# A change to a kernel

A Trainium2 kernel in raw Bass. Each change is traced through the code before it is run; then its result is given, and at the end why.

## The inputs

From the reference program:

~~~python
D_MODEL = 1024
BATCH = 1
SEQ = 256
DEPTH = 1
CTX_LEN = 256
GRID_W = 64
EPS = 1e-6
N_MOD = 6
GDN_HEADS = 8
GDN_HEAD_DIM = 128
GDN_WIDTH = GDN_HEADS * GDN_HEAD_DIM
GDN_CHUNK = 64
CONV_SIZE = 3
GLA_HEADS = 4
GLA_KEY_DIM = D_MODEL // 2
GLA_VALUE_DIM = D_MODEL
GLA_DK = GLA_KEY_DIM // GLA_HEADS
GLA_DV = GLA_VALUE_DIM // GLA_HEADS
GLA_GATE_RANK = 16
GLA_GATE_NORMALIZER = 16.0
GLA_CHUNK = 64
N_EXPERTS = 32
TOP_K = 4
D_EXPERT = D_MODEL
SWIGLU_LIMIT = 7.0
SWIGLU_ALPHA = 1.702
MOE_BLOCK = 128
IN_SPLITS = (GDN_WIDTH, GDN_WIDTH, GDN_WIDTH, GDN_WIDTH, 2 * GDN_HEADS, 2 * GDN_HEADS,
             GLA_KEY_DIM, GLA_KEY_DIM, GLA_VALUE_DIM, GLA_VALUE_DIM, 2 * GLA_GATE_RANK, 2 * D_MODEL)
D_IN = 4 * GDN_WIDTH + 4 * GDN_HEADS + 2 * GLA_KEY_DIM + 2 * GLA_VALUE_DIM + 2 * GLA_GATE_RANK + 2 * D_MODEL
F32 = jnp.float32
_first_inputs = first_inputs
_narrow_inputs = first_inputs
D_MIX = D_MODEL
N_HEADS_A = 8
HEAD_DIM_A = 64
Q_BLOCK = 128
N_HEADS_B = 8
def setup_inputs(seed=0):
    out = dict(first_inputs(seed))
    for name, value in second_inputs(seed + 1).items():
        if name != "x":
            out[name + "_2"] = value
    return out
def setup_inputs(seed=0):
    import zlib
    import numpy as np
    out = dict(_drawn_inputs(seed))
    spreads = {}
    factors = {'q_lat_norm_2': 4.714, 'conv_b_2': 6.953}
    for name, (base, spread) in spreads.items():
        noise = np.random.default_rng([zlib.crc32(name.encode()), seed]).standard_normal(out[name].shape)
        drawn = base * np.exp(spread * noise) if base else spread * noise
        out[name] = __import__('jax').numpy.asarray(drawn.astype(out[name].dtype))
    for name, factor in factors.items():
        out[name] = (out[name] * factor).astype(out[name].dtype)
    return out
~~~

## The kernel

This version passes the check below. Parts that the changes do not touch are left out, as marked.

~~~python
import math
from contextlib import ExitStack
import numpy as np
import concourse.bass as bass
from concourse import mybir
P = 128
D = 1024
KT = D // P
L = 256
NTILE = 2 * L // P
EPS = 1e-6
NMOD = 6
# ... lines 13 to 18 left out
NE = 32
TOPK = 4
EXPERT_RING = 8
EXPERT_UNITS = 12
GU_UNITS = KT // 2
SLOTS = 64
LIMIT = 7.0
ALPHA = 1.702
UNIT = 256
# ... lines 28 to 47 left out
class Scope:
# ... lines 49 to 58 left out
    def sb(self, name, shape, dt=F32):
        return self.ctx.enter_context(self.nc.sbuf_tensor(self.stage + name, shape, dt))
# ... lines 61 to 65 left out
    def sems(self, name, n):
        return [self.sem(f"{name}{i}") for i in range(n)]
# ... lines 68 to 76 left out
class Filler:
    def __init__(self, s, A, S):
        self.A, self.S = A, S
        self.w = s.sb("fill_w", [P, 2, KT, P])
        self.lent, self.w2 = None, None
        self.o = s.sb("fill_out", [P, 2, 2 * L])
        self.landed, self.stored = s.sems("fill_in", 6), s.sems("fill_stored", 2)
# ... lines 84 to 91 left out
    def load(self, sp, f):
        if f >= FILL:
            return
        before = self.earlier(f)
        if before:
            sp.wait_ge(self.done, before[-1] + 1)
        sp.dma_start(self.buffer(f), self.A.w_fill[f]).then_inc(self.landed[self.home[f]], 16)
    def ready(self, pe, f):
        pe.wait_ge(self.landed[self.home[f]], 16 * (len(self.earlier(f)) + 1))
# ... lines 101 to 131 left out
def mix_in_stage(nc, A, C, S):
    NU = NMOD * D // 512
    HEAD = 4
    NPJ = 12
    NQ = 4
    with Scope(nc, "mix_in_") as s:
        wm = s.sb("wm", [P, HEAD - 1, KT, 512])
        ring = s.sb("pj_ring", [P, 2, KT, UNIT])
# ... lines 140 to 151 left out
        gcol = s.sb("gate_col", [32, 2])
# ... lines 153 to 160 left out
        first = S.pkv[:, 8:16, :]
        junk = S.pq[:].rearrange("p a b -> p (a b)")[:, 0:D]
# ... lines 163 to 165 left out
        s_cc, s_c, s_z, s_const, s_x, s_gb, s_w, s_w2 = (s.sem("cond_in"), s.sem("cond_silu"), s.sem("cond_zero"), s.sem("tables_in"),
                                                         s.sem("x_in"), s.sem("gate_bias_in"), s.sems("mod_first_in", HEAD),
                                                         s.sems("mod_later_in", 2))
        s_full, s_free = s.sems("pm_full", 2), s.sems("pm_free", 2)
        s_col, s_ss, s_rv, s_rs, s_xn = s.sem("columns"), s.sem("squares"), s.sem("mean_square"), s.sem("rstd"), s.sem("xn")
        s_tr, s_xt, s_ab, s_ht, s_hc = s.sem("x_turned"), s.sem("x_copied"), s.sem("affine"), s.sem("hT_latent"), s.sem("hT_context")
        s_pw, s_pf, s_pe, s_k = s.sems("pj_in", 2), s.sems("pj_full", 2), s.sems("pj_copied", 2), s.sem("taps")
# ... lines 173 to 198 left out
        PER = [16 if latent(n) else 20 for n in range(NPJ)]
        TAPS_DONE = [sum(PER[:n + 1]) for n in range(NPJ)]
        with nc.Block() as block:
            @block.sync
            def _(sp):
                def unit(n):
# ... lines 205 to 207 left out
                    sp.dma_start(ring[:, z], A.w_in_units[unit_at(n)]).then_inc(s_pw[z], 16)
# ... lines 209 to 212 left out
                def leading(n):
                    sp.dma_start(wm[:, n] if n < HEAD - 1 else first, A.w_mod_units[n]).then_inc(s_w[n], 16)
# ... lines 215 to 228 left out
                sp.dma_start(gcol[:], A.gate_cols).then_inc(s_gi, 16)
# ... lines 230 to 232 left out
                sp.dma_start(S.g1, A.b_mod[:, 2 * D:3 * D].to_broadcast([P, D])).then_inc(s_gb, 16)
                sp.dma_start(S.g2, A.b_mod[:, 5 * D:6 * D].to_broadcast([P, D])).then_inc(s_gb, 16)
# ... lines 235 to 249 left out
                for h in range(1, HB):
                    sp.dma_start(S.lr[32 * h:32 * h + 32, :], S.lr[0:32, :]).then_inc(s_o, 16)
# ... lines 252 to 267 left out
            def _(act):
# ... lines 269 to 294 left out
                act.wait_ge(s_z, 1)
                act.activation(ccolp[:, :, 0:2], ccol[:], ACT.Silu).then_inc(s_c, 1)
                act.wait_ge(s_x, 16)
                for n, t in enumerate((2, 3, 0, 1)):
                    act.activation(junk, xc[:, t, :], ACT.Square, accum_out=ss[:, t:t + 1]).then_inc(s_ss, 1)
# ... lines 300 to 323 left out
                act.activation(al[:], gcol[:, 0:1], ACT.Exp).then_inc(s_a, 1)
                act.wait_ge(s_sp, 1)
                act.activation(nx[:], small[64:96, :], ACT.Copy).then_inc(s_sx, 1)
                act.activation(S.lr[0:32, :], small[96:128, :], ACT.Copy).then_inc(s_sx, 1)
# ... lines 328 to 483 left out
            def _(v):
                link = Chain(v, s_v)
                done = {"taps": 0}
                def convolve(n):
# ... lines 488 to 490 left out
                    for dr, dc in TAPS:
                        for j in range(2):
                            t = 2 * unit_at(n) + j
                            out = S.pq[:, t, :] if image_only else S.pkv[:, t - 8, :]
                            for image in ((True,) if image_only or dr else (True, False)):
# ... lines 496 to 503 left out
                                r0, r1 = max(0, -dr), min(nr, nr - dr)
                                c0, c1 = max(0, -dc), min(width, width - dc)
# ... lines 506 to 513 left out
                v.memset(ccolp[:], 0.0).then_inc(s_z, 1)
                v.memset(C.eps[:], EPS)
                v.wait_ge(s_const, 80)
                v.tensor_copy(selb[:], sel[:, 0:1].to_broadcast([P, P])).then_inc(s_sel, 1)
                v.wait_ge(s_ss, NTILE)
                v.tensor_scalar(ss[:], ss[:], 1.0 / D, EPS, ALU.mult, ALU.add).then_inc(s_rv, 1)
# ... lines 520 to 620 left out
def delta_scan_stage(nc, A, C, S):
# ... lines 622 to 627 left out
    PAIRS = (((0, 1), (2, 3)), ((3, 2), (1, 0)))
# ... lines 629 to 655 left out
    RING = 6
    TURN = {u: (i % RING, i // RING) for i, u in enumerate(USES)}
    assert len(TURN) == len(USES)
    with Scope(nc, "delta_scan_") as s:
# ... lines 660 to 670 left out
        S.fill.lent = st[:].rearrange("p a h n -> p (a h n)").rearrange("p (z k n) -> p z k n", z=2, k=KT)
# ... lines 672 to 687 left out
        full, free = s.sems("bank_full", RING), s.sems("bank_free", RING)
        F0, F1 = FILL_AT["delta_scan"]
        s_in, s_row = s.sem("tables_in"), s.sems("rows_in", 2)
        s_sqk, s_sqq = s.sem("k_squared"), s.sem("q_squared")
        s_ln, s_rtk, s_rtq, s_nk, s_nq = (s.sem(n) for n in ("logs", "k_roots", "q_roots", "k_normed", "q_normed"))
        s_mk, s_dm = s.sems("mask_added", 2), s.sems("decay_done", 2)
        s_x0, s_z = s.sem("x_start"), s.sem("tl_zeroed")
        s_bs, s_bl, s_sub, s_xs = s.sems("m_stored", 2), s.sem("m_in"), s.sems("column", 2), s.sems("x_stored", 2)
        s_x1, s_x2, s_x3 = s.sems("x_first_in", 2), s.sems("x_second_in", 2), s.sems("x_rest_in", 2)
        s_qr, s_qe, s_qg, s_eg, s_s = s.sems("q_rows_in", 2), s.sems("q_decay", 2), s.sems("qg_done", 2), s.sem("end_decay"), s.sem("state_done")
# ... lines 698 to 736 left out
        with nc.Block() as block:
            @block.sync
            def _(sp):
                sp.dma_start(strict[:], A.tri_masks).then_inc(s_in, 16)
                for d in d2:
                    sp.dma_start(tt[d][:].rearrange("p t h n -> p (t h n)"),
                                 A.decay_rows[d].rearrange("t h n -> (t h n)").rearrange("(o x) -> o x", o=1)
                                 .to_broadcast([P, TH * P])).then_inc(s_row[d], 16)
                sp.dma_start(egl[:].rearrange("p h d t -> p (h d t)"), A.decay_ends.to_broadcast([P, HA * 2 * NTILE])).then_inc(s_in, 16)
# ... lines 746 to 773 left out
                for d in d2:
                    copied(sp, ("y6", d, NTILE - 1))
                    sp.dma_start(qg[d].rearrange("p t h n -> p (t h n)"),
                                 A.decay_rows[d, 2:4].rearrange("t h n -> (t h n)").rearrange("(o x) -> o x", o=1)
                                 .to_broadcast([P, 2 * HA * P])).then_inc(s_qr[d], 16)
# ... lines 779 to 886 left out
            def _(v):
# ... lines 888 to 920 left out
                m.then_inc(s_z, 1)
                v.wait_ge(s_bl, 32)
                v.wait_ge(s_x0, 2)
                for n in range(BLK - 1):
                    for d in d2:
# ... lines 926 to 931 left out
                        v.scalar_tensor_tensor(o, xx[d][:, c, j:j + 1].to_broadcast([P, cn, ik]), beta[:, d, j:j + 1],
                                               bm[d][:, j:j + 1, i].to_broadcast([P, cn, ik]), ALU.mult, ALU.mult).then_inc(s_sub[d], 1)
# ... lines 934 to 999 left out
            def _(pe):
# ... lines 1001 to 1041 left out
                pe.wait_ge(s_z, 1)
# ... lines 1043 to 1141 left out
def linear_attention_stage(nc, A, C, S):
# ... lines 1143 to 1145 left out
    NH = HB
# ... lines 1147 to 1149 left out
    fills = S.fill
# ... lines 1151 to 1158 left out
    RING = 6
    TURN = {u: (i % RING, i // RING) for i, u in enumerate(USES)}
    with Scope(nc, "linear_") as s:
# ... lines 1162 to 1178 left out
        halves = lambda b: [b[:].rearrange("p h n -> p (h n)")[:, 1024 * i:1024 * (i + 1)].rearrange("p (h n) -> p h n", h=NH)
# ... lines 1180 to 1188 left out
        full, free = s.sems("bank_full", RING), s.sems("bank_free", RING)
        s_in, s_tab, s_x = s.sem("gate_w_in"), s.sem("tables_in"), s.sem("projections_in")
        s_z, s_w, s_ln, s_l, s_gt, s_gc, s_rest, s_gl = (s.sems(n, 2) for n in (
            "z_biased", "exp_abs", "softplus", "log_gate", "tile_sums", "chunk_sums", "exponent", "end_decay"))
        s_ex, s_m = s.sems("exped", 2), s.sems("scaled", 2)
# ... lines 1194 to 1212 left out
        with nc.Block() as block:
# ... lines 1214 to 1238 left out
            def _(pe):
                fill = lambda f: fills.multiply(pe, f, fbank[f % 2])
                def gate(d, h):
                    q = slice(32 * h, 32 * h + 32)
                    take(pe, ("z", d, h))
                    pe.matmul(flat(("z", d, h)), wg[q, d, :], S.lr[q, :], start=True, stop=True).then_inc(fullsem(("z", d, h)), 1)
# ... lines 1245 to 1264 left out
                for d in d2:
                    pe.wait_ge(s_m[d], 2)
# ... lines 1267 to 1284 left out
                for d in d2:
                    for c, (kk, qq) in enumerate(((ka[d], qa[d]), (kc[d], qc[d]))):
                        pe.wait_ge(s_m[d], 4 + 2 * c)
# ... lines 1288 to 1313 left out
            def _(act):
                copy_fill = lambda f: fills.copy(act, f, fbank[f % 2])
# ... lines 1316 to 1351 left out
                for d in d2:
                    act.wait_ge(s_rest[d], 1)
                    act.wait_ge(s_m[d], 1)
                    act.activation(z[d][:], w[d][:], ACT.Exp, scale=IG).then_inc(s_ex[d], 1)
                    copy_fill(F0 + 8 + d)
                for d in d2:
# ... lines 1358 to 1360 left out
                    act.wait_ge(s_m[d], 2)
# ... lines 1362 to 1365 left out
                for d in d2:
                    act.wait_ge(s_rest[d], 3)
                    act.wait_ge(s_m[d], 3)
                    exp_of(d, 0, gc[d][:], IG)
                    act.wait_ge(s_m[d], 4)
# ... lines 1371 to 1380 left out
            def _(v):
                def less(dst, src, at_, n, flip):
                    c = src.rearrange("p h (c n) -> p h c n", n=n)
                    o = dst.rearrange("p h (c n) -> p h c n", n=n)
                    r = c[:, :, :, at_:at_ + 1].to_broadcast(list(c.shape))
# ... lines 1386 to 1396 left out
                def times(d, dst, e, x, sc, n):
                    v.wait_ge(s_ex[d], n)
                    v.scalar_tensor_tensor(dst, e, sc, x, ALU.mult, ALU.mult).then_inc(s_m[d], 1)
# ... lines 1400 to 1418 left out
                for d in d2:
                    v.wait_ge(s_ln[d], 1)
                    v.scalar_tensor_tensor(z[d][:], z[d][:], 0.0, w[d][:], ALU.min, ALU.subtract).then_inc(s_l[d], 1)
                    v.wait_ge(s_l[d], 1)
# ... lines 1423 to 1459 left out
def merge_route_stage(nc, A, C, S):
    with Scope(nc, "merge_") as s:
        block_of = lambda n: S.ring[:, n:n + 4, :].rearrange("p a b -> p (a b)")
        pz = block_of(0).rearrange("p (c n) -> p c n", n=L)
        w, s_w = [block_of(4 + 4 * n).rearrange("p (k n) -> p k n", k=KT) for n in range(2)], s.sems("branch_weights_in", 2)
# ... lines 1465 to 1467 left out
        y, junk = ra, rb.rearrange("p h n -> p (h n)")
# ... lines 1469 to 1482 left out
        (s_in, s_pz, s_wo, s_x, s_sq, s_ss, s_v, s_rt, s_sil, s_ya, s_pa, s_t, s_y, s_z, s_xs, s_rs, s_tr, s_h, s_xt, s_xta, s_ln, s_sqb, s_pb) = (
            s.sem(n) for n in ("in", "branch_gates_in", "wo_in", "x_in", "squared", "sums", "chain", "rooted", "silu", "gated",
                               "branch", "mixed", "y_done", "out_done", "x_squares", "rstd_done", "turned", "h_done",
# ... lines 1486 to 1488 left out
        s_rw, s_tab, s_wa, s_rb, s_br, s_l, s_e, s_p, s_r, s_m = (s.sem(n) for n in (
# ... lines 1490 to 1494 left out
        with nc.Block() as block:
            @block.sync
            def _(sp):
# ... lines 1498 to 1514 left out
                sp.dma_start(br[:], A.b_router.to_broadcast([P, NE])).then_inc(s_rw, 16)
                sp.dma_start(tri, A.before_mask).then_inc(s_tab, 16)
                sp.dma_start(iota[:], A.iota[:, 0:NE]).then_inc(s_tab, 16)
                sp.dma_start(S.slot[:], A.iota[:, 0:SLOTS]).then_inc(s_tab, 16)
                sp.dma_start(S.shift[:], A.pass_start).then_inc(s_tab, 16)
# ... lines 1520 to 1541 stand in the diff
                g.tensor_tensor(sq[:], S.oa[:], S.oa[:], ALU.mult).then_inc(s_sq, 1)
                for b in (S.wgt, S.mask, S.pos, S.posp):
                    g.memset(b[:], 0.0).then_inc(s_m, 1)
                g.memset(oneb[:], 1.0).then_inc(s_m, 1)
                g.wait_ge(s_tab, 128)
                g.tensor_copy(trib[:], tri).then_inc(s_m, 1)
            @block.scalar
            def _(act):
# ... lines 1550 to 1552 left out
                for n, (r, first, width) in enumerate(((ra, 0, P), (rb, 4, 2 * P))):
                    act.wait_ge(s_ss, n + 1)
                    for b in range(4 if n == 0 else 2):
                        m = act.activation(r[:, 2 * b:2 * b + 2, :], bank[first + b][:], ACT.Ln, bias=C.eps[:],
# ... lines 1557 to 1572 left out
                def square(src, c):
                    act.activation(junk[:, 0:src.shape[1]], src, ACT.Square, accum_out=ss[:, c:c + 1]).then_inc(s_xs, 1)
# ... lines 1575 to 1582 left out
                act.wait_ge(s_z, 2)
                square(S.x[:, 0, :], 0)
                act.activation(rstd[:, 0:1], ss[:, 0:1], ACT.Sqrt, scale=1.0 / D, bias=C.eps[:]).then_inc(s_rs, 1)
                turned(0, 1)
                act.wait_ge(s_z, 3)
                square(S.x[:, 1, 0:512], 1)
                turned(1, 0)
                act.wait_ge(s_z, 4)
                square(S.x[:, 1, 512:D], 2)
                act.wait_ge(s_re, 1)
                act.activation(rstd[:, 1:2], ss[:, 2:3], ACT.Sqrt, scale=1.0 / D, bias=rest[:]).then_inc(s_rs, 1)
# ... lines 1594 to 1603 left out
            def _(pe):
# ... lines 1605 to 1621 left out
                for n, src in enumerate((S.oa, S.ob)):
# ... lines 1623 to 1650 left out
                def turn(t, h):
                    pe.wait_ge(s_z, 2 * t + h + 1)
# ... lines 1653 to 1657 left out
                def logits(t, h):
# ... lines 1659 to 1664 left out
                    if h:
                        m.then_inc(s_l, 1)
# ... lines 1667 to 1679 left out
                pe.wait_ge(s_m, 6)
# ... lines 1681 to 1687 left out
            def _(v):
# ... lines 1689 to 1693 left out
                link(v.scalar_tensor_tensor(S.oa[:], S.oa[:], gain[:, 0:1], ra[:], ALU.mult, ALU.mult))
                v.tensor_tensor(S.oa[:], S.oa[:], pz[:, 0:HA, :], ALU.mult).then_inc(s_ya, 1)
# ... lines 1696 to 1722 left out
                def update(t, h):
                    c = slice(512 * h, 512 * h + 512)
                    v.wait_ge(s_t, 2 * t + h + 1)
                    link(v.tensor_tensor(S.xn[:, t, c], bank[2 * t + h][:].rearrange("p a n -> p (a n)"),
                                         S.g1[:, c], ALU.mult))
                    v.tensor_tensor(S.x[:, t, c], S.x[:, t, c], S.xn[:, t, c], ALU.add).then_inc(s_z, 1)
# ... lines 1729 to 1733 left out
                def best(t):
                    v.wait_ge(s_l, t + 1)
# ... lines 1736 to 1744 left out
                v.tensor_scalar(rest[:], ss[:, 1:2], 1.0 / D, EPS, ALU.mult, ALU.add).then_inc(s_re, 1)
                v.wait_ge(s_m, 4)
# ... lines 1747 to 1757 left out
                route(v.tensor_tensor(one[:], iota[:].rearrange("p (a b n) -> p a b n", a=1, b=1).to_broadcast([P, 2, TOPK, NE]),
                                      idf[:, :, 0:TOPK].rearrange("p t (r o) -> p t r o", o=1).to_broadcast([P, 2, TOPK, NE]),
# ... lines 1760 to 1765 left out
                route(v.tensor_tensor(one[:], one[:], ex[:].rearrange("p t (r o) -> p t r o", o=1)
                                      .to_broadcast([P, 2, TOPK, NE]), ALU.mult))
# ... lines 1768 to 1774 left out
def load_expert_unit(sp, A, S, pair, u, z):
    dst = S.unit[z]
    if u < 2 * GU_UNITS:
        e, n = pair * 2 + u // GU_UNITS, u % GU_UNITS
        src = A.w_gu_units[bass.ds(e, 1), n].rearrange("e p n -> (e p) n")
# ... lines 1780 to 1785 stand in the diff
    PAIRS = NE // 2
    F = D
    bsel = s.sb("bsel", [3 * NE, 2, 2 * SLOTS], BF16)
    iota, shift, pick, bparts = S.slot, S.shift, S.pick, S.bparts
    picked = S.oa[:].rearrange("p h n -> p (h n)")
    sel, selw = (picked[:, 256 * n:256 * (n + 1)].rearrange("p (t j n) -> p t j n", t=2, j=2) for n in range(2))
    spare = S.h2T.rearrange("p k n -> p (k n)")
    xT = S.work[:, 0:KT * P].rearrange("p (k n) -> p k n", k=KT)
# ... lines 1794 to 1798 left out
    gb, lb, tb, yb = flat[0:2], flat[2:4], bank[4:6], flat[6:8]
    xb = [b.rearrange("p (k n) -> p k n", k=4) for b in (gb[0], lb[0])]
    landed, unit = S.landed, S.unit
    (s_used, s_sel, s_gx, s_xT, s_selw, s_pt, s_put, s_glu, s_lin, s_sig, s_hid, s_tr, s_trc,
# ... lines 1803 to 1806 left out
    def up_done(it, j):
        return it * PER + (RING + (j + 1) * GU_UNITS)
    def down_done(it):
        return it * PER + (RING + PER)
    def passes(eng, body):
# ... lines 1812 to 1814 left out
                known.append(eng.value_load(S.count[0:1, 0:1], min_val=0, max_val=L))
        body(0, ask)
        with eng.If(known[0] > SLOTS):
            with eng.Fori(1, L // SLOTS) as p:
                with eng.If(known[0] > p * SLOTS):
# ... lines 1820 to 1836 stand in the diff
        body(0)
        with sp.If(count > SLOTS):
            with sp.Fori(1, L // SLOTS) as p:
                with sp.If(count > p * SLOTS):
                    body(p)
    def gpsimd(g):
        g.sem_inc(s_used, RING)
        g.sem_inc(s_ac, 4)
        g.sem_inc(s_pt, 1)
        def body(p, ask):
            ask()
            with g.Fori(0, PAIRS) as i:
                it = p * PAIRS + i
                g.wait_ge(s_used, it * PER + (RING - GU_UNITS))
                for j in range(2):
                    m = g.tensor_copy(bsel[:, 0, j * SLOTS:(j + 1) * SLOTS],
                                      pick[:, bass.ds(i * 2 + j, 1)].to_broadcast([3 * NE, SLOTS]))
                m.then_inc(s_bs, 1)
                g.wait_ge(s_used, it * PER + RING)
                for j in range(2):
                    m = g.tensor_copy(bsel[:, 1, j * SLOTS:(j + 1) * SLOTS],
                                      pick[:, bass.ds(i * 2 + NE + j, 1)].to_broadcast([3 * NE, SLOTS]))
                m.then_inc(s_bd, 1)
            g.wait_ge(s_last, p * 4 + 4)
            g.sem_inc(s_ended, 1)
        passes(g, body)
    def vector(v):
# ... lines 1864 to 1876 left out
        def scaled(it):
            v.wait_ge(s_used, down_done(it))
            for h in range(2):
                v.tensor_tensor(ysb[:, h, :], yb[h], S.g2[:, 512 * h:512 * h + 512], ALU.mult).then_inc(s_yc, 1)
        def add(it, q, done=s_ac):
# ... lines 1882 to 1884 left out
        def hidden(it, j, between=lambda q: None):
            v.wait_ge(s_used, up_done(it, j))
            if j == 1:
                v.wait_ge(s_hid, it * 2 + 1)
            v.tensor_scalar(glu, gb[j], LIMIT, None, ALU.min).then_inc(s_glu, 1)
            v.tensor_scalar(lin, lb[j], LIMIT, -LIMIT, ALU.min, ALU.max).then_inc(s_lin, 1)
# ... lines 1891 to 1900 left out
        def body(p, ask):
# ... lines 1902 to 1904 left out
            first = p * PAIRS
            picks(0)
            weights(0, first)
            v.wait_ge(s_gx, first + 1)
            for k in range(KT // 2, KT):
                m = v.tensor_scalar(xT[:, k, :], xb[k // 4][:, k % 4, :], S.a2[:, k:k + 1], S.b2[:, k:k + 1],
                                    ALU.mult, ALU.add)
            m.then_inc(s_xv, 1)
            hidden(first, 0)
            hidden(first, 1)
            with v.Fori(0, PAIRS - 1) as i:
                it = p * PAIRS + i
# ... lines 1917 to 1923 left out
            scaled(first + (PAIRS - 1))
            for q in range(4):
                add(first + (PAIRS - 1), q, s_last)
            v.wait_ge(s_last, p * 4 + 4)
            v.sem_inc(s_ac, 4)
        passes(v, body)
    def scalar(act):
        def take(n, blocks=KT):
            act.wait_ge(s_gx, n + 1)
            for k in range(blocks):
                m = act.activation(xT[:, k, :], xb[k // 4][:, k % 4, :], ACT.Identity,
# ... lines 1935 to 1948 left out
        def body(p, ask):
            first = p * PAIRS
            take(first, KT // 2)
            gates(first)
            with act.Fori(0, PAIRS - 1) as i:
                it = p * PAIRS + i
# ... lines 1955 to 1957 left out
            middle(first + (PAIRS - 1), False)
        passes(act, body)
    def tensor(pe):
        halves = (slice(0, SLOTS), slice(SLOTS, P))
        def gather():
            for k in range(KT):
                for t in range(2):
                    m = pe.matmul(xb[k // 4][:, k % 4, :], S.xn[:, t, k * P:(k + 1) * P],
# ... lines 1966 to 1975 stand in the diff
                x = slice(j * SLOTS, (j + 1) * SLOTS)
                for b, c0 in ((gb[j], 0), (lb[j], F)):
                    for h in range(2):
                        pe.matmul(b[halves[h], :], bsel[:, 0, x], bparts[:, c0 + 512 * h:c0 + 512 * h + 512],
# ... lines 1980 to 1992 stand in the diff
        def spread(it, added):
            pe.wait_ge(s_put, it + 1)
            for q in range(4):
                t, h = q // 2, q % 2
# ... lines 1997 to 2004 left out
        def middle(it, odd, more):
# ... lines 2006 to 2020 left out
            for h in range(2):
                for j in range(2):
                    pe.matmul(yb[h][halves[j], :], bsel[:, 1, j * SLOTS:(j + 1) * SLOTS],
                              bparts[:, 2 * F + 512 * h:2 * F + 512 * h + 512], start=True, stop=False)
            pe.wait_ge(s_trc, it * 2 + 2)
            for n in range(4):
                u = 2 * GU_UNITS + n
                z = slot(u, odd)
                pe.wait_ge(landed[z], arrived(it, u, odd))
                for a in range(2):
                    f = 2 * n + a
                    c, hh = f % 4, f // 4
                    for h in range(2):
                        for j in range(2):
                            r0 = (2 * j + a) * F + 512 * h
                            m = pe.matmul(yb[h][halves[j], :], hidT[j][:, c, hh * SLOTS:(hh + 1) * SLOTS],
                                          unit[z][:, r0:r0 + 512], start=False, stop=(f == 7))
                m.then_inc(s_used, 1)
        def body(p, ask):
            first = p * PAIRS
# ... lines 2041 to 2047 stand in the diff
                ups(it + 1, 1)
                spread(it, added_before(it))
                middle(it + 1, 1, True)
                ups(it + 2, 0)
                spread(it + 1, added_before(it + 1))
            ask()
            middle(first + (PAIRS - 2), 0, True)
            ups(first + (PAIRS - 1), 1)
            spread(first + (PAIRS - 2), added_before(first + (PAIRS - 2)))
            middle(first + (PAIRS - 1), 1, False)
            spread(first + (PAIRS - 1), lambda n: (s_last, p * 4 + n))
            pe.wait_ge(s_last, p * 4 + 2)
            pe.sem_inc(s_ended, 1)
# ... lines 2061 to 2070 left out
class Cut:
    def __init__(self, flat):
        self.flat, self.at = flat, 0
    def __call__(self, *shape):
        n = math.prod(shape)
        part = self.flat[:, self.at:self.at + n]
        self.at += n
        names = "abcd"[:len(shape)]
        if len(shape) == 1:
            return part
        return part.rearrange(f"p ({' '.join(names)}) -> p {' '.join(names)}", **dict(zip(names[1:], shape[1:])))
def second_layer_programs(A, C, S, s, bank, out):
# ... lines 2083 to 2085 left out
    ring = Cut(S.ring[:].rearrange("p a n -> p (a n)"))
    wi = ring(3, KT, 512)
    proj = ring(2, IN2)
    bias = ring(H2, 2, L)
    first = ring.at
    qz, ka = ring(H2, L), ring(H2 // 2, L)
    wu = bias.rearrange("p h t n -> p (h t n)").rearrange("p (z k n) -> p z k n", z=2, k=KT)
    wd = ring.flat[:, first:first + 2 * D].rearrange("p (z n) -> p z n", z=2)
    late = Cut(wi.rearrange("p a k n -> p (a k n)"))
    wo, qb, kb = late(KT, D), late(H2, L)[0:HQ], late(H2, L)[0:HQ]
    last = Cut(wi.rearrange("p a k n -> p (a k n)"))
    last.at = KT * D
    cv, ge, ac, zo = last(2, 2, L), last(2, L), last(2, L), last(2, D)
# ... lines 2099 to 2106 left out
    part = Cut(S.tail[:, 0, :])(2, 2, 512)
    kc = Cut(S.xn[:].rearrange("p a n -> p (a n)"))(2, H2, HQ)
    yo = S.xn
    half = Cut(S.oa[:].rearrange("p k n -> p (k n)"))
    vb, gpost = half(2, H2, HD), half(D)
    gf = S.fill.o[:].rearrange("p a n -> p (a n)")
    sc = Cut(gf)(2, 2, L)
# ... lines 2114 to 2120 stand in the diff
    rr = s.sb("rr", [P, 2])
    rope = s.sb("rope", [P, 2, 2, ROPE // 2])
    t1, t2 = s.sb("t1", [P, H2, ROPE // 2]), s.sb("t2", [P, H2, ROPE // 2])
    r1 = s.sb("r1", [P, 4, ROPE // 2])
    mx, rs = s.sb("mx", [P, 2, 2]), s.sb("rs", [P, 2, 2, H2])
# ... lines 2126 to 2128 left out
    pu, py, pt = [bank[n][:].rearrange("p (r a) n -> p r (a n)", r=2) for n in (2, 3)], (0, 1, 6, 7), (4, 5)
    s_w = s.sems("w_in", 3)
    u_in, d_in = s.sems("up_in", 2), s.sems("down_in", 2)
    d_free = s.sems("down_used", 2)
    up, conv, gel, hidden = s.sems("up_done", 2), s.sems("conv_done", 2), s.sems("gelu_done", 2), s.sems("hid_done", 2)
# ... lines 2134 to 2136 left out
    (s_gc, s_gf, s_up, s_bias, s_wo, s_z, s_m, s_gg, s_t, s_ha, s_hd, s_p, s_c, s_sq, s_rt, s_n, s_xd, s_rr) = (s.sem(n) for n in (
# ... lines 2138 to 2144 left out
            "scores", "biased", "negmax", "exped", "turned", "turned_copied", "o_done", "recip", "y_done", "y_squares",
            "y_roots", "y_turned", "y_copied", "first_part", "out_done", "joined", "out_squares", "out_roots",
            "out_norms"))
    STEPS = [(a, t, c) for a in range(2) for t in range(2) for c in range(H2 // 2)]
# ... lines 2149 to 2161 stand in the diff
        sp.dma_start(wuq, A.w_uq.rearrange("(k p) n -> p k n", p=P)).then_inc(s_up, 16)
        sp.dma_start(wukv, A.w_ukv.rearrange("(k p) n -> p k n", p=P)).then_inc(s_up, 16)
        sp.wait_ge(s_p, 2)
        block_in(3)
# ... lines 2166 to 2168 left out
        sp.dma_start(gpost, A.norm_mix_post.to_broadcast([P, D])).then_inc(s_wo, 16)
# ... lines 2170 to 2173 left out
        sp.dma_start(gpost2, A.norm_ffn_post.to_broadcast([P, D])).then_inc(s_g2, 16)
# ... lines 2175 to 2197 left out
    def tensor(pe):
# ... lines 2199 to 2226 left out
        for t in range(2):
            if t:
                pe.wait_ge(s_z, 1)
# ... lines 2230 to 2363 left out
        def ups(z, landed):
            pe.wait_ge(u_in[z], landed)
            for g in range(2):
                for k in range(KT):
                    m = pe.matmul(pu[z][:, g, :], wu[:, z, k, g * P:(g + 1) * P], hT2[:, k, :],
                                  start=(k == 0), stop=(k == KT - 1))
            m.then_inc(up[z], 1)
# ... lines 2371 to 2387 left out
        with pe.Fori(0, FT // 2 - 1) as i:
            for z in range(2):
                downs(z, i + 1)
                ups(z, i * 16 + 32)
# ... lines 2392 to 2398 left out
    def scalar(act):
        def square(src, c):
            act.activation(junk[:, 0:src.shape[1]], src, ACT.Square, accum_out=stat[:, c:c + 1]).then_inc(s_sq, 1)
# ... lines 2402 to 2417 left out
        act.wait_ge(s_z, 1)
# ... lines 2419 to 2465 left out
        for n, (a, t, c) in enumerate(STEPS):
# ... lines 2467 to 2477 left out
            if n in (10, 14):
                if n == 10:
                    act.wait_ge(s_sq, 8)
                    act.sem_inc(s_ys, 1)
# ... lines 2482 to 2493 left out
        def root_of(src, c, ready, n, sem):
            act.wait_ge(*ready)
            act.activation(junk[:], src, ACT.Square, accum_out=stat[:, c:c + 1]).then_inc(s_ys, 1)
            act.wait_ge(s_ys, n)
            act.activation(rstd[:, c:c + 1], stat[:, c:c + 1], ACT.Sqrt, scale=1.0 / D, bias=C.eps[:]).then_inc(sem, 1)
# ... lines 2499 to 2527 left out
    def vector(v):
# ... lines 2529 to 2536 left out
        v.sem_inc(s_z, 1)
        v.wait_ge(s_gc, 16)
        v.tensor_tensor(gg[:], gcol[:, 0:KT], gcol[:, 2 * KT + 5:], ALU.mult).then_inc(s_gg, 1)
# ... lines 2540 to 2543 left out
        norm(v.tensor_scalar(stat[:, 0:2], stat[:, 0:2], 1.0 / D, EPS, ALU.mult, ALU.add))
        norm(v.reciprocal(stat[:, 0:2], stat[:, 0:2]))
        v.wait_ge(s_gf, 16)
        v.wait_ge(s_rt, 1)
        for t in range(2):
            v.scalar_tensor_tensor(X[:, t, :], S.x[:, t, :], rstd[:, t:t + 1], gf, ALU.mult, ALU.mult).then_inc(s_xd, 1)
        v.wait_ge(s_sq, 4)
        norm(v.tensor_scalar(stat[:, 10:12], stat[:, 10:12], 1.0 / D, EPS, ALU.mult, ALU.add))
# ... lines 2552 to 2558 left out
        for k in range(5):
            v.wait_ge(s_lt, min(5, k // 2 * 2 + 2))
            v.tensor_scalar(cT[:, k, :], flat(k // 2)[:, (k % 2) * L:(k % 2 + 1) * L],
                            gcol[:, KT + k:KT + k + 1], None, ALU.mult).then_inc(s_ct, 1)
# ... lines 2563 to 2612 left out
        def gain(a, t, b):
            v.wait_ge(s_yt, 2 * a + t + 1)
            for k in range(4):
                kk = 4 * a + k
                m = v.tensor_scalar(yT[:, kk, t * P:(t + 1) * P], b[:, k, :], gcol[:, KT + 5 + kk:KT + 6 + kk], None,
# ... lines 2618 to 2648 left out
        def join(t, h):
            v.wait_ge(s_f, 2 * t + h + 1)
            v.wait_ge(s_po, (3, 7)[t] + h)
            v.scalar_tensor_tensor(yo[:, t, 512 * h:512 * h + 512], flat((4, 2)[t] + h),
                                   rstd[:, 7 + 2 * t:8 + 2 * t], part[:, t, h, :], ALU.mult, ALU.add).then_inc(s_yo, 1)
# ... lines 2654 to 2680 left out
        with v.Fori(0, FT // 2) as i:
            for z in range(2):
# ... lines 2683 to 2697 left out
                v.sem_inc(conv[z], 1)
# ... lines 2699 to 2744 left out
def build(nc, A, out):
    with Scope(nc) as s:
        C, S = Bag(), Bag()
# ... lines 2748 to 2750 left out
        S.a2, S.b2 = s.sb("a2", [P, KT]), s.sb("b2", [P, KT])
        S.g = s.sb("gates", [P, 2, D])
        S.g1, S.g2 = S.g[:, 0, :], S.g[:, 1, :]
        with Scope(nc) as mix:
            S.hT = mix.sb("hT", [P, KT, 2 * L])
            S.lr = mix.sb("lr", [P, 2 * L])
            S.oa = mix.sb("oa", [P, HA, L])
            S.fill = Filler(mix, A, S)
# ... lines 2759 to 2763 left out
            S.ob = mix.sb("ob", [P, HB * 2, L])
            linear_attention_stage(nc, A, C, S)
            S.x = S.ob[:].rearrange("p (a b) n -> p a (b n)", a=2)
            S.xn = S.fill.w[:].rearrange("p a k n -> p a (k n)")
# ... lines 2768 to 2777 stand in the diff
            S.bparts = mix.sb("bias_parts", [3 * NE, 3 * D], BF16)
            S.work = S.hT[:].rearrange("p k n -> p (k n)")
            merge_route_stage(nc, A, C, S)
            experts_and_second_layer(nc, A, C, S, out)
def layouts(x):
# ... lines 2783 to 2785 left out
    W = 4 * D
    cuts = np.cumsum([0, D, D, D, D, 16, 16, 512, 512, D, D, 32, 2 * D])
    part = lambda i: w_in[:, cuts[i]:cuts[i + 1]]
    cols = np.concatenate([part(0), part(1), part(2)], axis=1)
    tiles = lambda w: w.reshape(KT, P, -1, P).transpose(2, 1, 0, 3)
    whole = tiles(np.concatenate([part(7), part(8)], axis=1))
    latent = tiles(np.concatenate([part(6), part(3), part(9), part(11)], axis=1))
    a = {
        "xall": f(np.concatenate([x["ctx"][0], x["x"][0]], axis=0).reshape(NTILE, P, D)),
# ... lines 2795 to 2802 left out
        "w_small": f(np.concatenate([part(5), part(4), part(10)], axis=1).reshape(KT, P, 64).transpose(1, 0, 2)),
# ... lines 2804 to 2807 left out
        "w_gu_units": f(x["w_gu"][0].reshape(NE, 4, 2, P, 2 * D).transpose(0, 1, 3, 2, 4).reshape(NE, 4, P, 4 * D)),
        "w_down_units": f(x["w_down"][0].reshape(NE // 2, 2, 4, 2, P, D).transpose(0, 2, 4, 1, 3, 5)
                          .reshape(NE // 2, 4, P, 4 * D)),
        "bias_blocks": f(np.concatenate([x["b_gu"][0], x["b_down"][0]], axis=1).reshape(NE, 4, 768).transpose(1, 0, 2)
                         .reshape(P, 768)),
        "final_norm_g": f(x["final_norm_g"][None]),
        "w_in_2": f(x["w_in_2"][0]), "w_uq": f(x["w_uq_2"][0]), "w_ukv": f(x["w_ukv_2"][0]), "w_o": f(x["w_o_2"][0]),
        "gains2_col": f(np.concatenate([col(x["norm_mix_pre_2"], KT), col(x["q_lat_norm_2"], 3), col(x["kv_lat_norm_2"], 2),
                                        col(x["out_norm_a_2"], 4), col(x["out_norm_b_2"], 4),
                                        col(x["final_norm_g"], KT)], axis=1)),
# ... lines 2818 to 2855 left out
    which = np.tile(np.eye(NE, dtype=np.float32), (3, 2))
# ... lines 2857 to 2860 left out
        "pass_start": f(np.broadcast_to(np.arange(L // SLOTS) * SLOTS, (P, L // SLOTS))),
        "consts": f(np.stack([np.eye(P), np.ones((P, P))], axis=1)),
        "pick_masks": pick, "tri_masks": f(tri), "sel": f(sel),
        "scan_masks": f(np.broadcast_to(scan[None], (P, 4, 2 * L))),
    }
# ... lines 2866 to 2872 stand in the diff
        A.__dict__[name] = nc.dram_tensor("in_" + name, a.shape, mybir.dt.from_np(a.dtype), kind="ExternalInput").ap()
    A.fill_whole = nc.dram_tensor("fill_whole", (3 * HB, P, 2 * L), F32).ap()
    A.fill_latent = nc.dram_tensor("fill_latent", (HB + 2 * HA + NPARKED, P, L), F32).ap()
    A.decay_rows = nc.dram_tensor("decay_rows", (2, NTILE, HA, P), F32).ap()
    A.beta_rows = nc.dram_tensor("beta_rows", (2, NTILE, HA, P), F32).ap()
    A.decay_ends = nc.dram_tensor("decay_ends", (1, HA * 2 * NTILE), F32).ap()
    A.bias_split = nc.dram_tensor("bias_split", (3, P, 768), BF16).ap()
    A.block_m, A.block_tt, A.block_t = (nc.dram_tensor(n, (2, P, BLK * BLK), F32).ap()
                                        for n in ("block_m", "block_tt", "block_t"))
    out = nc.dram_tensor("out", (1, L, D), F32, kind="ExternalOutput").ap()
# ... lines 2883 to 2885 left out
~~~

## The check

Each version is built for the chip and then run in the instruction-level simulator with its race detector on. The run must end, and the outputs must be finite and agree with the reference within bounds. A version can fail by a data race, a semaphore race, a deadlock, NaN or inf, wrong values, a read of memory that it has not written, or a refusal by the build. The simulator fills memory that was never written with NaN and refuses most reads of bytes that still belong to an earlier tile.

## Change 1, to the kernel above

~~~diff
--- before.py
+++ after.py
@@ -1520,22 +1520,29 @@
                 for n in range(3):
                     sp.dma_start(S.bparts[n * NE:(n + 1) * NE].rearrange("e (b c) -> e b c", b=4),
                                  A.bias_split[n].rearrange("(b e) c -> e b c", b=4)).then_inc(s_tab, 16)
+                load_expert_unit(sp, A, S, 0, 0, EXPERT_RING)
                 sp.wait_ge(s_pa, 1)
                 sp.dma_start(w[0], A.w_out.rearrange("(k p) n -> p k n", p=P)).then_inc(s_wo, 16)
                 sp.dma_start(S.pick[:], A.bias_pick).then_inc(s_tab, 16)
+                load_expert_scraps(sp, A, S, 0, 4)
                 sp.wait_ge(s_pa, 2)
                 sp.dma_start(S.x[:], A.xall[2:4].rearrange("t p d -> p t d")).then_inc(s_x, 16)
-                for n in (4, 5):
-                    load_expert_unit(sp, A, S, 0, n, n)
+                for n in (3, 4):
+                    load_expert_unit(sp, A, S, 0, n, n - 1)
                 sp.wait_ge(S.fill.done, F1)
                 sp.wait_ge(s_y, 4)
-                for n in (0, 1, 7):
-                    load_expert_unit(sp, A, S, 0, n, n)
+                for n, z in ((8, 6), (9, 7), (6, 5)):
+                    load_expert_unit(sp, A, S, 0, n, z)
                 sp.wait_ge(s_t, 4)
-                for n in (2, 3):
-                    load_expert_unit(sp, A, S, 0, n, n)
+                for n in (1, 2):
+                    load_expert_unit(sp, A, S, 0, n, n - 1)
                 sp.wait_ge(s_xs, 3)
-                load_expert_unit(sp, A, S, 0, 6, 6)
+                load_expert_unit(sp, A, S, 0, 5, 4)
+                sp.wait_ge(s_z, 4)
+                load_expert_scraps(sp, A, S, 4, 6)
+                sp.wait_ge(s_l, 2)
+                sp.wait_ge(s_m, 6)
+                load_expert_scraps(sp, A, S, 6, 8)
                 sp.wait_ge(s_tab, 128)
             @block.gpsimd
             def _(g):
@@ -1780,6 +1787,9 @@
     else:
         src = A.w_down_units[bass.ds(pair, 1), u - 2 * GU_UNITS].rearrange("e p n -> (e p) n")
     sp.dma_start(dst, src).then_inc(S.landed[z], 16)
+def load_expert_scraps(sp, A, S, c0, c1):
+    for c in range(c0, c1):
+        sp.dma_start(S.scraps[c], A.w_gu_units[1, GU_UNITS - 1][:, 512 * c:512 * c + 512]).then_inc(S.landed[EXPERT_RING + 1], 16)
 def expert_programs(A, C, S, s, bank):
     RING = EXPERT_RING
     PER = EXPERT_UNITS
@@ -1820,17 +1830,25 @@
                     body(p, ask)
     def sync(sp):
         def body(p):
+            for n in range(RING + 2, 2 * RING):
+                sp.wait_ge(s_used, p * (PAIRS * PER) + n)
+                load_expert_unit(sp, A, S, n // PER, n % PER, (n - 2) % RING)
             with sp.Fori(0, PAIRS // 2 - 1) as i:
-                for n in range(RING, RING + 2 * PER):
+                for n in range(2 * RING, 2 * RING + 2 * PER):
                     sp.wait_ge(s_used, (p * PAIRS + i * 2) * PER + (n + 1))
-                    load_expert_unit(sp, A, S, i * 2 + n // PER, n % PER, n % RING)
-            for n in range(RING, 2 * PER):
+                    load_expert_unit(sp, A, S, i * 2 + n // PER, n % PER, (n - 2) % RING)
+            for n in range(2 * RING, 2 * PER):
                 sp.wait_ge(s_used, p * (PAIRS * PER) + ((PAIRS - 2) * PER + n + 1))
-                load_expert_unit(sp, A, S, PAIRS - 2 + n // PER, n % PER, n % RING)
+                load_expert_unit(sp, A, S, PAIRS - 2 + n // PER, n % PER, (n - 2) % RING)
             with sp.If(count > p * SLOTS + SLOTS):
-                for n in range(RING):
-                    sp.wait_ge(s_used, p * (PAIRS * PER) + (PAIRS * PER + n + 1))
-                    load_expert_unit(sp, A, S, 0, n, n)
+                load_expert_unit(sp, A, S, 0, 0, RING)
+                for n in range(1, 7):
+                    sp.wait_ge(s_used, p * (PAIRS * PER) + (PAIRS * PER + n + 2))
+                    load_expert_unit(sp, A, S, 0, n, n - 1)
+                load_expert_scraps(sp, A, S, 0, 8)
+                for n in (8, 9):
+                    sp.sem_inc(S.landed[n - 2], 16)
+                    load_expert_unit(sp, A, S, 0, n, n - 2)
             sp.wait_ge(s_used, p * (PAIRS * PER) + (PAIRS * PER + 3))
             sp.sem_inc(s_ended, 1)
         count = sp.value_load(S.count[0:1, 0:1], min_val=0, max_val=L)
@@ -1966,10 +1984,24 @@
                                   sel[:, t].rearrange("p j n -> p (j n)"), start=(t == 0), stop=(t == 1))
             m.then_inc(s_gx, 1)
         def slot(n, odd):
-            return (PER * odd + n) % RING
+            return (PER * odd + n - 2) % RING
         def arrived(it, n, odd):
-            return it * (2 * PER) + (16 * ((PER * odd + n) // RING + 1) - 2 * PER * odd)
-        def ups(it, odd):
+            return it * (2 * PER) + (16 * ((PER * odd + n - 2) // RING + 1) - 2 * PER * odd)
+        def part(u, odd, lead, c):
+            if lead and u == 7:
+                return S.scraps[c]
+            z = RING if lead and u == 0 else u - 1 if lead else slot(u, odd)
+            return unit[z][:, 512 * c:512 * c + 512]
+        def here(it, u, odd, lead):
+            if lead and u == 0:
+                pe.wait_ge(landed[RING], it + 16)
+            elif lead and u == 7:
+                pe.wait_ge(landed[RING + 1], it * 8 + 128)
+            elif lead:
+                pe.wait_ge(landed[u - 1], it * (2 * PER) + 16)
+            else:
+                pe.wait_ge(landed[slot(u, odd)], arrived(it, u, odd))
+        def ups(it, odd, lead=False):
             pe.wait_ge(s_xT, it + 1)
             pe.wait_ge(s_bs, it + 1)
             for j in range(2):
@@ -1980,13 +2012,11 @@
                                   start=True, stop=False)
                 for k in range(KT):
                     u = j * GU_UNITS + k // 2
-                    z, r0 = slot(u, odd), 2 * F * (k % 2)
                     if k % 2 == 0:
-                        pe.wait_ge(landed[z], arrived(it, u, odd))
-                    for b, c0 in ((gb[j], 0), (lb[j], F)):
+                        here(it, u, odd, lead)
+                    for b, c0 in ((gb[j], 0), (lb[j], 2)):
                         for h in range(2):
-                            m = pe.matmul(b[halves[h], :], xT[:, k, x],
-                                          unit[z][:, r0 + c0 + 512 * h:r0 + c0 + 512 * h + 512],
+                            m = pe.matmul(b[halves[h], :], xT[:, k, x], part(u, odd, lead, 4 * (k % 2) + c0 + h),
                                           start=False, stop=(k == KT - 1))
                     if k % 2:
                         m.then_inc(s_used, 1)
@@ -2041,7 +2071,7 @@
             pe.wait_ge(s_sel, first + 1)
             gather()
             pe.wait_ge(s_xv, p + 1)
-            ups(first, 0)
+            ups(first, 0, True)
             with pe.Fori(0, PAIRS // 2 - 1) as i:
                 it = p * PAIRS + i * 2
                 middle(it, 0, True)
@@ -2114,7 +2144,8 @@
     yT = S.h2T
     late0 = Cut(S.late[:].rearrange("p a n -> p (a n)"))
     wuq, gpost2 = late0(3, H2 * HQ), late0(D)
-    junk, gcol = s.sb("junk", [P, D]), s.sb("gcol", [P, 2 * KT + 5 + KT])
+    junk = S.ahead[:, 0, 0:D]
+    gcol = s.sb("gcol", [P, 2 * KT + 5 + KT])
     gg, stat, rstd, warm = s.sb("gg", [P, KT]), s.sb("stat", [P, 18]), s.sb("rstd", [P, 16]), s.sb("warm", [P, 1])
     gcol2, taps = s.sb("gcol2", [P, KT]), s.sb("cw", [P, FT, 8])
     zero = s.sb("zero", [P, 512], BF16)
@@ -2149,13 +2180,13 @@
     BIASED = [2 * n + 1 for n in range(len(STEPS) // 2)]
     def early(sp):
         sp.dma_start(gcol[:], A.gains2_col).then_inc(s_gc, 16)
-        sp.dma_start(gf, A.final_norm_g.to_broadcast([P, D])).then_inc(s_gf, 16)
         sp.dma_start(rope[:], A.rope).then_inc(s_up, 16)
     def sync(sp):
         def block_in(v):
             c, n = BLOCKS[v]
             sp.dma_start(wi[:, v % 3, :, 0:n], A.w_in_2[:, c:c + n]
                          .rearrange("(k p) n -> p k n", p=P)).then_inc(s_w[v % 3], 16)
+        sp.dma_start(gf, A.final_norm_g.to_broadcast([P, D])).then_inc(s_gf, 16)
         for v in range(3):
             block_in(v)
         sp.wait_ge(s_z, 1)
@@ -2768,10 +2799,16 @@
             S.h2T = mix.sb("h2T", [P, 2, D])[:].rearrange("p a (b n) -> p (a b) n", n=L)
             S.wgt, S.mask, S.pos, S.posp = (mix.sb(n, [P, 2, NE + 2]) for n in ("wgt", "mask", "pos", "posp"))
             S.count = mix.sb("count", [P, 1], I32)
-            S.ring, S.landed = mix.sb("expert_ring", [P, 12, 2 * D]), mix.sems("expert_landed", EXPERT_RING)
+            S.ring, S.landed = mix.sb("expert_ring", [P, 12, 2 * D]), mix.sems("expert_landed", EXPERT_RING + 2)
             S.late, S.tail = mix.sb("late", [P, 2, 2 * D]), mix.sb("tail", [P, 2, 2 * D])
-            S.unit = [S.ring[:, 2 * z:2 * z + 2, :].rearrange("p a n -> p (a n)") for z in range(6)]
+            S.ahead = mix.sb("ahead", [P, 2, 2 * D])
+            S.unit = [S.ring[:, 2 * z:2 * z + 2, :].rearrange("p a n -> p (a n)") for z in range(2, 6)]
             S.unit += [b[:].rearrange("p a n -> p (a n)") for b in (S.late, S.tail)]
+            S.unit += [S.ring[:, 2 * z:2 * z + 2, :].rearrange("p a n -> p (a n)") for z in range(2)]
+            S.unit += [S.ahead[:].rearrange("p a n -> p (a n)")]
+            branch, fills = S.oa[:].rearrange("p h n -> p (h n)"), S.fill.o[:].rearrange("p a n -> p (a n)")
+            S.scraps = [S.lr[:]] + [branch[:, 512 * n:512 * n + 512] for n in (1, 2, 3)]
+            S.scraps += [S.g1[:, 512 * n:512 * n + 512] for n in range(2)] + [fills[:, 512 * n:512 * n + 512] for n in range(2)]
             S.fill.w2 = (S.tail[:, 0, :].rearrange("p (a k n) -> p a k n", a=2, k=KT))
             S.pick = mix.sb("bias_pick", [3 * NE, 2 * NE])
             S.slot, S.shift = mix.sb("slot_number", [P, SLOTS]), mix.sb("pass_start", [P, L // SLOTS])
@@ -2866,7 +2903,7 @@
 def kernel(**inputs):
     import concourse.bacc as _bacc
     from concourse.bass_utils import run_bass_kernel_spmd as _run
-    nc = _bacc.Bacc("TRN2", target_bir_lowering=False, num_devices=1)
+    nc = _bacc.Bacc("TRN2", target_bir_lowering=False, num_devices=1, dynamic_dma_scratch_size=1024)
     arrays = {**layouts(inputs), **tables()}
     A = Bag()
     for name, a in arrays.items():
~~~

### Trace

1. Hunks in order.
 - Merge sync: unit 0 goes to index 8 at once; units 3,4 → 2,3; 8,9,6 → 6,7,5; 1,2 → 0,1; 5 → 4. Eight 512-column "scraps" carry unit 7.
 - `load_expert_scraps` is new and increments `landed[9]`.
 - Expert `sync`: slot is now `(n - 2) % RING`, with different first and last trips.
 - Tensor: `slot`, `arrived`, `part`, `here`, and a `lead` flag on `ups`.
 - Second layer: `junk` moves to `S.ahead`; the `gf` load moves from `early` to `sync`.
 - `build`: `S.ahead`, ten `landed` semaphores, reordered `S.unit`, `S.scraps`.
 - Bacc: `dynamic_dma_scratch_size=1024`.

2. Memory behind each unit. Units 0..3 are ring rows 4-5, 6-7, 8-9, 10-11; 4 is `late`, 5 is `tail`, 6 and 7 are rows 0-1 and 2-3, 8 is `ahead`. In merge, `pz` is rows 0-3, `w[0]` rows 4-7, `w[1]` rows 8-11.
 Is each overwritten only after its reader? Units 3,4 enter rows 8-11 after `s_pa` 2, the guard that rows 8-11 had before. Units 8,9 enter rows 0-3 after `s_y` 4, the old guard of `pz`. Units 1,2 enter rows 4-7 after `s_t` 4, the old guard of `w[0]` with w_out. `tail` keeps `fill.done`, and `late` keeps `s_xs` 3. The memory moved together with its guard.

3. Scraps. `w_gu_units[1, GU_UNITS - 1]` is pair 0, u=7: e = 7//4 = 1, n = 3, matching. Eight pieces of 512 make 4096. `lr` is 512 wide; `oa` is 8×256 = 2048, so pieces 1..3 end at 2048, while `picked` takes columns 0..511 only. `g1` gives 2 and `fill.o` (2×512) gives 2. All are default-dtype SBUF tiles like the ring, so the matmul operands are alike in kind.
 Is `oa` still being read? The load follows `sp.wait_ge(s_pa, 1)`, the wait that also lets w_out overwrite `w[0]`; branch 0 reads `S.oa` with that weight, so its matmuls are past. `lr` is read in the linear stage, `pe.matmul(..., S.lr[q, :], ...)`, and no printed later line reads it.
 `g1`: `update` reads it in the multiply that precedes, through `link`, the add carrying `s_z`; four updates give `s_z` 4, which the scrap load awaits.
 `fill.o`: guarded by `s_l` 2 and `s_m` 6. What merge keeps there is left out (1469-1482), as is any fill copy or store in that stage.

4. Can the new sync waits deadlock? `s_m` 6 needs `g.tensor_copy(trib[:], tri)`, which follows `g.wait_ge(s_tab, 128)`. The s_tab loads are tri, iota, slot, shift, three bparts and pick: 8×16 = 128, all issued by sync above the new waits. `s_l` and `s_z` need no DMA queued after them in the printed order. No cycle.

5. Slots and counts, pass 0. Lead: u=0 from index 8, wait 16; u=1..6 from 0..5, wait 16; u=7 waits 8×16 = 128 on `landed[9]`. `middle`: u=8 slot 6, 16·(6//8+1) = 16; u=9 slot 7, 16; u=10 slot 0, 16·(8//8+1) = 32, the second load after u=1. Odd, it=1, u=0: slot 2, 24+32−24 = 32, after u=3 and n=12. Even, it=2, u=0: slot (−2)%8 = 6, wait 48+16·(−1+1) = 48; slot 6 got n=8, 16, 24, three loads. Correct.

6. Reuse in `sync`. `s_used` starts at 8. n=10 waits 10, two units consumed, and u=1 in slot 0 is the second. n=15 waits 15: u=6 consumed. n=16 waits 17: u=8, the ninth unit, consumed. A middle trip, i=3, n=20: global 92, wait 93, so 85 units consumed; slot 2 last held global 84, the 85th. The last trip i=6 ends at 39+144 = 183; the tail loop runs 168+16 = 184 to 191, pair 14+16//12 = 15, units 4..11. None is missed or doubled.

7. Next pass, if any. n=1 waits 192+3 = 195, so 187 consumed; slot 0 last held 186, the 187th. n=6 waits 200: all 192 consumed. Scraps and slots 6,7 load after that. Slots 0..5 get 24 loads per pass; 6 and 7 get 23, and `sp.sem_inc(S.landed[n - 2], 16)` makes 24×16 = 384 = it·24 at it=16. Could that increment satisfy an old wait early? PE's last wait on slot 6 precedes consumption of n=184, which sync has seen through `s_used` 200. `landed[8]` wants 16+16 and `landed[9]` 128+128; both are supplied.

8. Weight columns. `c = 4 * (k % 2) + c0 + h` with c0 = 0 or 2: times 512 equals the old `r0 + c0 + 512*h` (2F=2048, F=1024). Same columns.

9. Second layer. `wi` covers rows 0-5, now slots 6, 7, 0, and loads after `s_used` 195, i.e. 187 units consumed. Those slots last held 184, 185, 186: consumed. `gf` overwrites `fill.o` on sync after the same wait, while scraps were consumed in the pass's first `ups`. `v.wait_ge(s_gf, 16)` still has its single load. `junk` as a 1024-wide slice of `ahead` serves `junk[:]` and `junk[:, 0:n]`; index 8 is read only by the lead, long before ScalarE's final phase.

10. Space: `ahead` costs 2·2048·4 = 16 KiB per partition. The Trainium skill's SBUF page gives 16 KiB of descriptor scratch for SWDGE; lowering it to 1024 bytes returns 15 KiB if counted per partition, and `junk` returns 4 KiB in the second layer. The total cannot be formed. All printed DMAs are issued from sync, which the skill's DMA page makes HWDGE, needing no SBUF ring; GpSimd queues among the omitted lines are unseen. Two more semaphores are added; the total cannot be counted.

11. Weighing. Every printed count, guard and column closes. The riskiest new access is scraps 6,7 into `fill.o` during merge; printed cover is `sp.wait_ge(s_l, 2)` and `sp.wait_ge(s_m, 6)`, with hidden users of `fill.o`, `lr` and `oa` the remaining exposure, then space. The likely result is a pass; a data race there would be the next possibility.

Verdict before the run: it passes the check (chance of passing: 77 in 100).

### Result

The version passed the check. It also gave the right result on a Trainium2 chip.

## Why change 1 passed

A near version failed with a data race:

~~~text
RaceCondition: Single-core race (core 0)
WRITE(fill_out) without proper synchronization with prior op READ(fill_out) which is Pool instruction #38, but this WRITE is only synchronized with Pool instructions through #36. The current op is SDMA packets on HWDGE queue of SP (qSPDynamicHW) engines 0,1,2,3,4,5,6,7,8,9,10,11,12,13,14,15 (#196 on engine 0).
Prior Instruction I-4455 :  PL TensorCopy wait:S[merge_tables_in]>=128 out=[dt.bfloat16@merge_trib_set:[[128, 128], [1, 128]]] in=[dt.float32@fill_out_set+512:[[1024, 128], [1, 128]]]  update:S[merge_mask_done]++1
[cut]
~~~

From that version to this one:

~~~diff
--- before.py
+++ after.py
@@ -1542,4 +1542,5 @@
                 load_expert_scraps(sp, A, S, 4, 6)
                 sp.wait_ge(s_l, 2)
+                sp.wait_ge(s_m, 6)
                 load_expert_scraps(sp, A, S, 6, 8)
                 sp.wait_ge(s_tab, 128)
~~~

The weakest place is the reuse of `S.fill.o` while merge is running. `S.scraps` now ends with two 512-column pieces of it, and `load_expert_scraps(sp, A, S, 6, 8)` overwrites both by DMA.

The near version's message shows who still reads there. `fill_out_set+512` is the input of Pool's TensorCopy into `merge_trib_set`, which is `g.tensor_copy(trib[:], tri).then_inc(s_m, 1)`. So `tri` lies in those bytes. The reported write is an SP DMA ordered after Pool only through #36, while the copy is #38.

The one differing line is `sp.wait_ge(s_m, 6)`. Printed GpSimd code raises `s_m` by four memsets, the `oneb` memset and this copy, 4 + 1 + 1 = 6. A value of 6 therefore requires the copy to be complete. `sp.wait_ge(s_l, 2)` waits on logits of TensorE, and the run shows that it does not order SP behind the copy.

The deciding rule comes from the message and the code: a DMA that overwrites a tile whose last reader is on another engine than the DMA's issuer must wait on a semaphore that this reader raises, or on one that can rise only after that reader is done. The Trainium skill's DMA page puts any such wait on the issuing sequencer, which is where the line stands. The other moved units keep the guards of the rows they enter.

The trace in hindsight. The forecast was right. Steps 3, 4 and 11 decided it: step 3 names `s_m` 6 as part of the guard on `fill.o`, step 4 ties it to `g.tensor_copy(trib[:], tri)`, and step 11 ranks those scraps as the riskiest access. That `tri` itself lies in `fill.o` was not reached; its placement is left out, and the near version's message supplies it. 

Steps 3 and 10 rested on left-out lines: hidden users of `fill.o`, `lr` and `oa`, and the space total. The build and the run close those doubts for this version, and the chip result agrees. The next-pass refill in step 7 is sound by count, but whether the run entered a second pass is not shown.

To carry over. When a prefetch is moved into a buffer that an earlier stage borrowed for small tables, list every reader of those bytes on every engine and check that the DMA's issuer waits for counts that can be complete only after every one of those readers is done.
